# A change to a kernel

A Trainium2 kernel in Tile. Each change is traced through the code before it is run; then its result is given, and at the end why.

## The inputs

From the reference program:

~~~python
D_MODEL = 1024
BATCH = 1
SEQ = 256
DEPTH = 1
D_MIX = D_MODEL
ATT_WIDTH = D_MIX // 2
RET_WIDTH = D_MIX - ATT_WIDTH
ATT_HEADS = 8
ATT_KV_HEADS = 2
ATT_HEAD_DIM = ATT_WIDTH // ATT_HEADS
IDX_HEADS = 4
IDX_DIM = 64
TOPK_MAX = 256
Q_BLOCK = 128
RET_HEADS = 4
RET_HEAD_DIM = RET_WIDTH // RET_HEADS
RET_CHUNK = 128
ROPE_BASE = 10000.0
N_BUCKETS = 32
MAX_DISTANCE = 128
N_EXPERTS = 32
TOP_K = 4
D_FF = D_MODEL
SWIGLU_ALPHA = 1.702
SWIGLU_LIMIT = 7.0
MOE_BLOCK = 256
LN_EPS = 1e-5
DN_ALPHA = (2 * DEPTH) ** 0.25
DN_BETA = (8 * DEPTH) ** -0.25
IN_SPLITS = (ATT_WIDTH, ATT_KV_HEADS * ATT_HEAD_DIM, ATT_KV_HEADS * ATT_HEAD_DIM,
             IDX_HEADS * IDX_DIM, IDX_DIM, IDX_HEADS,
             RET_WIDTH, RET_WIDTH, RET_WIDTH, RET_WIDTH)
D_IN = sum(IN_SPLITS)
kernel_name = "dsa_retention_hybrid_moe_deepnorm"
_drawn_inputs = setup_inputs
def setup_inputs(seed: int = 0) -> dict:
    key = jax.random.key(seed)
    ks = jax.random.split(key, 20)
    f32 = jnp.float32
    D = D_MODEL
    nrm = lambda k, s: jax.random.normal(k, s, f32)
    col_scale = np.ones((D_IN,), np.float32)
    offs = np.concatenate([[0], np.cumsum(IN_SPLITS)])
    for j in (2, 8):
        col_scale[offs[j]:offs[j + 1]] = DN_BETA
    w_in = nrm(ks[3], (DEPTH, D, D_IN)) * D ** -0.5 * jnp.asarray(col_scale)
    return {
        "x": nrm(ks[0], (BATCH, SEQ, D)),
        "c": nrm(ks[1], (BATCH, D)),
        "rel_bias": nrm(ks[2], (N_BUCKETS, ATT_HEADS)) * 0.5,
        "w_ada": nrm(ks[4], (DEPTH, D, 6 * D)) * D ** -0.5 * 0.2,
        "b_ada": nrm(ks[5], (DEPTH, 6 * D)) * 0.01,
        "w_in": w_in,
        "ret_norm_g": 1.0 + 0.05 * nrm(ks[6], (DEPTH, RET_WIDTH)),
        "w_out": nrm(ks[7], (DEPTH, D_MIX, D)) * D_MIX ** -0.5 * DN_BETA,
        "ln1_g": 1.0 + 0.05 * nrm(ks[8], (DEPTH, D)),
        "ln1_b": 0.01 * nrm(ks[9], (DEPTH, D)),
        "w_router": nrm(ks[10], (DEPTH, D, N_EXPERTS)) * D ** -0.5,
        "b_router": 0.01 * nrm(ks[11], (DEPTH, N_EXPERTS)),
        "w_gate_up": nrm(ks[12], (DEPTH, N_EXPERTS, D, 2 * D_FF)) * D ** -0.5 * DN_BETA,
        "b_gate_up": 0.01 * nrm(ks[13], (DEPTH, N_EXPERTS, 2 * D_FF)),
        "w_down": nrm(ks[14], (DEPTH, N_EXPERTS, D_FF, D)) * D_FF ** -0.5 * DN_BETA,
        "b_down": 0.01 * nrm(ks[15], (DEPTH, N_EXPERTS, D)),
        "ln2_g": 1.0 + 0.05 * nrm(ks[16], (DEPTH, D)),
        "ln2_b": 0.01 * nrm(ks[17], (DEPTH, D)),
    }
def setup_inputs(seed=0):
    import zlib
    import numpy as np
    out = dict(_drawn_inputs(seed))
    spreads = {}
    factors = {'b_ada': 4.021,
     'ret_norm_g': 4.169,
     'ln1_b': 4.172,
     'b_router': 7.644,
     'b_gate_up': 25.749,
     'b_down': 8.0,
     'ln2_b': 5.761,
     'rel_bias': 2.757}
    for name, (base, spread) in spreads.items():
        noise = np.random.default_rng([zlib.crc32(name.encode()), seed]).standard_normal(out[name].shape)
        drawn = base * np.exp(spread * noise) if base else spread * noise
        out[name] = __import__('jax').numpy.asarray(drawn.astype(out[name].dtype))
    for name, factor in factors.items():
        out[name] = (out[name] * factor).astype(out[name].dtype)
    return out
~~~

## The kernel

This version passes the check below. Parts that the changes do not touch are left out, as marked.

~~~python
import math
from contextlib import ExitStack
import numpy as np
import concourse.bass as bass
import concourse.tile as tile
from concourse import mybir
F32 = mybir.dt.float32
F32R = mybir.dt.float32r
I32 = mybir.dt.int32
AF = mybir.ActivationFunctionType
OP = mybir.AluOpType
AX = mybir.AxisListType
SEQ, D, H = 256, 1024, 8
E, FF, CAP = 32, 1024, 64
LIMIT = CAP
NEG, PICKED, PAD = -1.0e30, -3.0e38, 3.0e38
ALPHA = 2.0 ** 0.25
EPS = 1e-5
RING = 6
DBG = None
MODS = 2
SPLIT = 192
def constants():
    f = np.float32
    i = np.arange(128)
    ident = np.eye(128, dtype=f)
    flip = ident[::-1].copy()
    below = (i[:, None] < i[None, :]).astype(f)
    acausal = np.where(i[None, :] > i[:, None], f(NEG), f(0))
    inv = (f(1.0) / (f(10000.0) ** (np.arange(0, 128, 2, dtype=f) / f(128)))).astype(f)
    ang = (np.arange(SEQ, dtype=f)[:, None] * inv[None, :]).astype(f).T
    cos = np.concatenate([np.cos(ang), np.cos(ang)]).astype(f)
    sin = np.concatenate([np.sin(ang), -np.sin(ang)]).astype(f)
    cst = np.concatenate([ident, flip, below, acausal, cos, sin], 1)
    u = 255 - np.arange(384)
    n = np.maximum(u, 0)
    nf = np.maximum(n, 1).astype(f)
    large = 16 + (np.log(nf / f(16)) / f(math.log(8.0)) * f(16)).astype(np.int32)
    bucket = np.where(n < 16, n, np.minimum(large, 31))
    hot = np.zeros((33, 384), f)
    hot[bucket, np.arange(384)] = 1
    hot[:, u < 0] = 0
    hot[32, u < 0] = 1
    lg = np.log(1.0 - 2.0 ** (-5.0 - np.arange(4)))
    dec = np.zeros((1, 4 * 384))
    for h in range(4):
        dec[0, h * 384:h * 384 + 256] = np.exp(lg[h] * np.arange(256)) * 128 ** -0.5
        dec[0, h * 384 + 256:(h + 1) * 384] = np.exp(-lg[h] * i)
    return {"cst": cst.astype(f), "hot": hot, "dec": dec.astype(f)}
def layer(ctx, tc, t, out):
    nc = tc.nc
    V, A, G, T = nc.vector, nc.scalar, nc.gpsimd, nc.tensor
    keep = ctx.enter_context(tc.tile_pool(name="keep", bufs=1))
    ring = ctx.enter_context(tc.tile_pool(name="ring", bufs=RING))
    psum = ctx.enter_context(tc.tile_pool(name="psum", bufs=2, space=bass.MemoryType.PSUM))
    dram = ctx.enter_context(tc.tile_pool(name="dram", bufs=1, space=bass.MemoryType.DRAM))
    pre = ExitStack()
    wk = pre.enter_context(tc.tile_pool(name="wk", bufs=1))
    def dbg(name, ap):
        if DBG is not None and name in DBG:
            nc.gpsimd.dma_start(out=DBG[name], in_=ap)
    def ps(tag, shape=(128, 512), name=None):
        return psum.tile(list(shape), F32, name=name or "ps_" + tag, tag=tag, bufs=4 if tag == "g" else 2)
    def mm(o, l, r, start=True, stop=True):
        T.matmul(o, l, r, start=start, stop=stop)
    def sb(name, *shape, pool=None, dt=F32, bufs=1, tag=None):
        return (pool or wk).tile(list(shape), dt, name=name, tag=tag or name, bufs=bufs)
    load = nc.sync.dma_start
    small = A.dma_start
    def spare(name, i, dt=F32):
        return ring.tile([128, 2048], dt, name=name, tag=f"x{i}", bufs=1)
    def rtile():
        return ring.tile([128, 2048], F32, name="w", tag="w", bufs=RING)
    scr7 = spare("scr7", 7).rearrange("p (i c) -> p i c", i=4)
    scr8, scr9, scr10 = spare("scr8", 8), spare("scr9", 9), spare("scr10", 10)
    scr6 = spare("scr6", 6)
    ident = sb("ident", 128, 128, pool=keep)
    small(out=ident, in_=t["cst"][:, 0:128])
    c8 = sb("c8", 8, 128)
    small(out=c8, in_=t["c"].rearrange("o (k p) -> (o k) p", p=128))
# ... lines 81 to 87 left out
    slots = sb("slots", 128, CAP, pool=keep)
    G.iota(slots, pattern=[[1, CAP]], base=1, channel_multiplier=0, allow_small_or_imprecise_dtypes=True)
    if LIMIT < CAP:
        G.memset(slots[:, LIMIT:], -1.0)
# ... lines 92 to 95 left out
    pc = ps("t")
    T.transpose(pc[:, 0:8], sg, ident[0:8, 0:8])
    cT = sb("cT", 128, 8, 32)
    V.tensor_copy(cT, pc[:, 0:8, None].to_broadcast([128, 8, 32]))
    mods, b_ada = {}, {}
    def mod_bias(part):
        b_ada[part] = sb("b_ada", 128, 512)
        G.memset(b_ada[part], 0.0)
        small(out=b_ada[part][0:128:32], in_=t["b_ada"][0, part * 2048:(part + 1) * 2048].rearrange("(a b) -> a b", b=512))
    def mod_step(part, k):
        if k == 0:
            mods[part] = ps("s", name="pm")
        pm = mods[part]
        w = rtile()
        load(out=w, in_=t["w_ada"][0, k * 128:(k + 1) * 128, part * 2048:(part + 1) * 2048])
        for j in range(4):
            mm(pm[32 * j:32 * j + 32], cT[:, k], w[:, j * 512:(j + 1) * 512], k == 0, k == 7)
    def mod_row(part):
        row = sb("modrow", 128, 512, pool=keep)
        V.tensor_add(row, mods[part], b_ada[part])
        return row
    def mod_cols(row, lo, n):
        pt = ps("t", (128, 4, 128), name="pmt")
        for b in range(4):
            T.transpose(pt[:, b], row[:, b * 128:(b + 1) * 128], ident)
        col = sb(f"mc{lo}{n}", 128, n, 4, bufs=2)
        V.tensor_copy(col, pt.rearrange("p b (j q) -> p j b q", q=32)[:, lo:lo + n, :, 0])
        return col
    def bcast_row(dst, row, j, add):
        pb = ps("t", name="pb")
        mm(pb, ident[:, 32 * j:32 * j + 1].to_broadcast([128, 128]), row)
        V.tensor_scalar(dst, pb, add, None, op0=OP.add)
    mod_bias(0)
# ... lines 129 to 132 left out
    fd = dram.tile([8, 384], F32, name="fd")
    nc.gpsimd.dma_start(out=fd, in_=f8)
    hank = sb("hank", 128, H, 256, tag="k8a")
    fap = fd[:]
    nc.gpsimd.dma_start(out=hank, in_=bass.AP(tensor=fap.tensor, offset=fap.offset, ap=[[1, 128], [384, H], [1, 256]]))
    dec = scr9[0:1, 0:1536]
    small(out=dec, in_=t["dec"])
# ... lines 140 to 156 left out
    pb = ps("t")
    T.transpose(pb[:, 0:16], ln8, ident[0:16, 0:16])
    A.activation(lnc, pb[:, 0:16], AF.Copy)
    cst = sb("cst", 128, 896)
# ... lines 161 to 171 left out
    for b in range(8):
        if b % 2 == 0:
            xT.append(ps("g", (128, 2, 256), name="xT"))
        for s in range(2):
            T.transpose(xT[b // 2][:, b % 2, s * 128:(s + 1) * 128], xn[s][:, b * 128:(b + 1) * 128], ident)
    bias = sb("bias", 128, H, 256, pool=keep, tag="nn")
    for h in range(0, H, 2):
        pb = ps("t", (128, 2, 256), name="pbias")
        mm(pb, flip, hank[:, h:h + 2])
        A.activation(bias[:, h:h + 2], pb, AF.Copy)
    row = mod_row(0)
    ca = mod_cols(row, 0, 4)
    sha = ca[:, 0:2].rearrange("p a b -> p (a b)")
    sc1 = sb("sc1", 128, 8)
    V.tensor_scalar(sc1, ca[:, 2:4].rearrange("p a b -> p (a b)"), 1.0, None, op0=OP.add)
    hh = spare("hh", 0, F32R).rearrange("p (k t) -> p k t", k=8)
    hl = spare("hl", 1, F32R).rearrange("p (k t) -> p k t", k=8)
    for b in range(8):
        src = xT[b // 2][:, b % 2]
        if b % 2 == 0:
            f2 = sb("hfull", 128, 2, 256, bufs=2, tag="zT")
        f = f2[:, b % 2]
        A.activation(f, src, AF.Identity, bias=sha[:, b:b + 1], scale=sc1[:, b:b + 1])
        V.tensor_copy(hh[:, b], f)
        V.tensor_sub(hl[:, b], f, hh[:, b].bitcast(F32))
    queue = [(p, k) for p in (1, 2) for k in range(8)]
    def mod_next(n=1):
        for p, k in queue[:n]:
            mod_step(p, k)
        del queue[:n]
    nsplit = [0]
    def split(w, views):
        i = nsplit[0]
        nsplit[0] += 1
        hi = spare("whi", 2 + 2 * (i % 2), F32R)
        lo = spare("wlo", 3 + 2 * (i % 2), F32R)
        for src, dst in views:
            A.activation(dst(hi), src, AF.Copy)
            (G if i % 4 == 3 and i < 13 else V).tensor_tensor(dst(lo), src, dst(hi).bitcast(F32), op=OP.subtract)
        return hi, lo
    def w_in(c0, n):
        w = rtile()
        wv = w[:, 0:8 * n].rearrange("p (k c) -> p k c", k=8)
        load(out=wv, in_=t["w_in"][0, :, c0:c0 + n].rearrange("(k p) c -> p k c", p=128))
        hi, lo = split(w, [(w[:, 0:8 * n], lambda d: d[:, 0:8 * n])])
        return [d[:, 0:8 * n].rearrange("p (k c) -> p k c", k=8) for d in (hi, lo)]
    def w_in_q(r):
        w = rtile()
        wv = w.rearrange("p (k g c) -> p k g c", k=8, g=2)
        for g in range(2):
            load(out=wv[:, :, g], in_=t["w_in"][0, :, 256 * g + 64 * r:256 * g + 64 * r + 128]
                 .rearrange("(k p) c -> p k c", p=128))
        hi, lo = split(w, [(wv[:, :, :, 64 * b:64 * b + 64],
                            lambda d, b=b: d.rearrange("p (b k g c) -> p b k g c", b=2, k=8, g=2)[:, b])
                           for b in range(2)])
        return [d.rearrange("p (b k c) -> p b k c", b=2, k=8) for d in (hi, lo)]
    def proj_t(po, w, c0, m):
        hi, lo = w
        for k in range(8):
            mm(po, hi[:, k, c0:c0 + m], hh[:, k], k == 0, False)
            mm(po, hi[:, k, c0:c0 + m], hl[:, k], False, False)
        for k in range(8):
            mm(po, lo[:, k, c0:c0 + m], hh[:, k], False, k == 7)
    def proj_n(po, w, s):
        hi, lo = w
        ss = slice(s * 128, (s + 1) * 128)
        for k in range(8):
            mm(po, hh[:, k, ss], hi[:, k], k == 0, False)
            mm(po, hl[:, k, ss], hi[:, k], False, False)
        for k in range(8):
            mm(po, hh[:, k, ss], lo[:, k], False, k == 7)
    w = w_in(1024, 68)
    pk = ps("g")
# ... lines 245 to 258 left out
    for s in range(2):
        T.transpose(pw[:, 4 * s:4 * s + 4], wiT[:, s * 128:(s + 1) * 128], ident[0:4, 0:4])
    wi = sb("wi", 128, 8)
    V.tensor_scalar(wi, pw[:, 0:8], 0.0625, None, op0=OP.mult)
    score = []
    for s in range(2):
# ... lines 265 to 286 left out
        V.tensor_scalar(sc, sc, PICKED, NEG, op0=OP.not_equal, op1=OP.mult)
    qaT = sb("qaT", 128, 4, 256, tag="k4a")
    for r in range(0, 4, 2):
        hi, lo = w_in_q(r)
# ... lines 291 to 309 left out
        for b2 in range(2):
# ... lines 311 to 323 left out
    def softmax(s, r):
        n = 128 * (s + 1)
        for g in range(2):
# ... lines 327 to 345 left out
            for b in range(2):
                for k in range(s + 1):
                    T.transpose(pp[:, b, k * 128:(k + 1) * 128], lg[:, b, k * 128:(k + 1) * 128], ident)
            c0 = 0 if s == 0 else 128
            A.activation(pt_[g][:, r:r + 2, c0:c0 + n], pp[:, :, 0:n], AF.Copy)
    qrT = rotary(rot[:, 0], 1092, 0)
# ... lines 352 to 376 left out
    for r in range(0, 4, 2):
        po = ps("g", (128, 2, 256), name="po")
        for b in range(2):
            for g in range(2):
                o = po[64 * g:64 * g + 64, b]
                mm(o, va[:, 0, 64 * g:64 * g + 64], pt_[g][:, r + b, 0:256], True, False)
                mm(o[:, 128:256], va[:, 1, 64 * g:64 * g + 64], pt_[g][:, r + b, 256:384], False, True)
        pos.append(po)
    at = scr9[:, 0:1536].rearrange("p (h c) -> p h c", h=4)
# ... lines 386 to 395 left out
    def cat(k, src):
        A.activation(ch[:, k:k + 2], src, AF.Copy)
        V.tensor_sub(cl[:, k:k + 2], src, ch[:, k:k + 2].bitcast(F32))
# ... lines 399 to 401 left out
    for s in range(2):
        po = ps("g", (128, 4, 128), name="po")
        for h in range(4):
            mm(po[:, h], at[:, h, s * 128:(s + 1) * 128], vr[:, 0, h * 128:(h + 1) * 128], True, s == 0)
            if s:
                mm(po[:, h], at[:, h, 256:384], vr[:, 1, h * 128:(h + 1) * 128], False, True)
        st = sb("st", 128, 4, 6, bufs=2)
        mv = sb("mv", 128, 4, 2, bufs=2)
        for h in range(4):
            V.bn_stats(st[:, h], po[:, h])
            V.bn_aggr(mv[:, h], st[:, h])
        sd = sb("sd", 128, 4, bufs=2)
        A.activation(sd, mv[:, :, 1], AF.Sqrt, bias=epsc)
        V.reciprocal(sd, sd)
        for h in range(4):
            V.tensor_scalar(rn[:, s, h * 128:(h + 1) * 128], po[:, h], mv[:, h, 0:1], sd[:, h:h + 1],
                            op0=OP.subtract, op1=OP.mult)
        V.tensor_mul(rn[:, s], rn[:, s], gr[:, s])
    nn = sb("nn", 128, 2, D, pool=keep, tag="nn")
# ... lines 421 to 433 left out
    for r in range(0, 4, 2):
        w = rtile()
        wv = w.rearrange("p (b c) -> p b c", b=2)
        for g in range(2):
# ... lines 438 to 440 left out
    for h in range(0, 4, 2):
        w = rtile()
        load(out=w.rearrange("p (b c) -> p b c", b=2), in_=t["w_out"][0, 512 + 128 * h:512 + 128 * (h + 2), :]
             .rearrange("(b p) c -> p b c", p=128))
# ... lines 445 to 461 left out
    w_ha = sb("w_ha", 128, 8, E)
    V.tensor_tensor(w_ha, w_rt, ha[:, :, None].to_broadcast([128, 8, E]), op=OP.mult)
    def out_proj(ks, s, j):
        ss, js = slice(s * 128, (s + 1) * 128), slice(j * 512, (j + 1) * 512)
        for k in ks:
            hi, lo = [d.rearrange("p (b c) -> p b c", b=2)[:, k % 2, js] for d in wos[k // 2]]
            mm(pz[s][j], ch[:, k, ss], hi, k == 0, False)
            mm(pz[s][j], cl[:, k, ss], hi, False, False)
            mm(pz[s][j], ch[:, k, ss], lo, False, k == 7)
    def out_all(k2):
        for s in range(2):
            for j in range(2):
                out_proj((2 * k2, 2 * k2 + 1), s, j)
    def split_wo(k2):
        wos.append(split(wo[k2], [(wo[k2], lambda d: d)]))
    pz = [[ps("g", name="pz") for _ in range(2)] for _ in range(2)]
    wos = []
# ... lines 479 to 481 left out
    for h in (0, 2):
        pp = ps("t", (128, 2, 256), name="pp")
        for b in range(2):
            for s in range(2):
                T.transpose(pp[:, b, s * 128:(s + 1) * 128], rn[:, s, (h + b) * 128:(h + b + 1) * 128], ident)
        cat(4 + h, pp)
    split_wo(2)
# ... lines 489 to 493 left out
    w_hb = sb("w_hb", 128, 8, E)
    V.tensor_tensor(w_hb, w_rt, hb[:, :, None].to_broadcast([128, 8, E]), op=OP.mult)
    V.tensor_reduce(part[:, 1], w_hb.rearrange("p k e -> p e k"), axis=AX.X, op=OP.add)
    pw = ps("s", (128, 2, 256), name="pw")
    mm(pw[:, 0, 0:E], ones, part[:, 0])
    mm(pw[:, 1, 0:E], ones, part[:, 1], True, False)
    mm(pw[:, 1, 0:E], ones[0:1, :], b_rt, False, True)
    sums = sb("sums", 128, 2, E)
    A.activation(sums, pw[:, :, 0:E], AF.Copy)
# ... lines 503 to 507 left out
    for s in range(2):
        st = sb("lst", 128, 2, 6, bufs=2)
        pr = ps("s")
        z = nn[:, s]
        for j in range(2):
            js = slice(j * 512, (j + 1) * 512)
            out_proj((6, 7), s, j)
            V.tensor_mul(z[:, js], pz[s][j], ga[:, js])
            V.scalar_tensor_tensor(z[:, js], xn[s][:, js], ALPHA, z[:, js], op0=OP.mult, op1=OP.add)
            pn = ps("t", (128, 4, 128), name="pn")
            for b in range(4):
                T.transpose(pn[:, b], z[:, j * 512 + b * 128:j * 512 + (b + 1) * 128], ident)
            zT = sb("zT", 128, 4, 128, bufs=2)
            A.activation(zT, pn, AF.Copy)
            V.bn_stats(st[:, j], z[:, js])
            for b in range(4):
                k = 4 * j + b
                mm(pr[:, 0:E], zT[:, b], w_ha[:, k], k == 0, k == 7)
        mv = sb("lmv", 128, 2, bufs=2)
        V.bn_aggr(mv, st)
        sd = sb("lsd", 128, 2, bufs=2)
        A.activation(sd[:, 0:1], mv[:, 1:2], AF.Sqrt, bias=epsc)
        V.reciprocal(sd[:, 0:1], sd[:, 0:1])
        V.tensor_scalar(sd[:, 1:2], mv[:, 0:1], -1.0, None, op0=OP.mult)
        lraw = sb("lraw", 128, E, bufs=2)
        V.scalar_tensor_tensor(lraw, sums[:, 0], sd[:, 1:2], pr[:, 0:E], op0=OP.mult, op1=OP.add)
        V.scalar_tensor_tensor(lgt[:, s, 4:36], lraw, sd[:, 0:1], sums[:, 1], op0=OP.mult, op1=OP.add)
        V.max(top[:, s], lgt[:, s])
        V.match_replace(rest[:, s], top[:, s], lgt[:, s], PICKED)
        V.tensor_scalar(msk[:, s], rest[:, s, 4:36], PICKED, None, op0=OP.is_equal)
        V.tensor_mul(sd[:, 1:2], sd[:, 0:1], sd[:, 1:2])
        A.activation(z, z, AF.Identity, bias=sd[:, 1:2], scale=sd[:, 0:1])
    dbg("nn", nn)
    prk = ps("s", (128, 2, 256), name="prk")
    mm(prk[:, 0, 0:E], below, msk[:, 0])
    mm(prk[:, 1, 0:E], ones, msk[:, 0], True, False)
    mm(prk[:, 1, 0:E], below, msk[:, 1], False, True)
    rk = sb("rk", 128, 2, E, pool=keep)
    V.scalar_tensor_tensor(rk, prk[:, :, 0:E], 1.0, msk, op0=OP.add, op1=OP.mult)
    gate = sb("gate", 128, 2, E, pool=keep)
    def finish_routing():
        nv0 = sb("nv0", 128, 2, pool=keep)
        den = sb("den", 128, 2, pool=keep)
        V.tensor_scalar(nv0, top[:, :, 4], -1.0, None, op0=OP.mult)
        for s in range(2):
            A.activation(gate[:, s], lgt[:, s, 4:36], AF.Exp, bias=nv0[:, s:s + 1], scale=1.0)
            V.scalar_tensor_tensor(gate[:, s], gate[:, s], 1.0, msk[:, s], op0=OP.mult, op1=OP.mult,
                                   accum_out=den[:, s:s + 1])
        V.reciprocal(den, den)
        for s in range(2):
            V.tensor_scalar(gate[:, s], gate[:, s], den[:, s:s + 1], None, op0=OP.mult)
        V.scalar_tensor_tensor(late, rk, float(LIMIT) + 0.5, gate, op0=OP.is_gt, op1=OP.mult)
        nc.gpsimd.dma_start(out=late_d.rearrange("(s p) e -> p s e", p=128), in_=late)
        most = sb("most", 128, 1, pool=keep)
        V.tensor_reduce(most, rk, axis=AX.XY, op=OP.max)
        pm = ps("s")
        T.transpose(pm[0:1, 0:128], most, ident)
        V.tensor_reduce(most[0:1], pm[0:1, 0:128], axis=AX.X, op=OP.max)
        V.tensor_scalar(over, most[0:1], float(LIMIT) + 0.5, None, op0=OP.is_gt)
    late = sb("late", 128, 2, E, pool=keep)
    late_d = dram.tile([256, E], F32, name="late_d")
    over = sb("over", 1, 1, pool=keep, dt=I32)
    gf = sb("gf", 128, D, pool=keep)
    pre.close()
    mk = ctx.enter_context(tc.tile_pool(name="mk", bufs=2))
    acc = mk.tile([128, 2, D], F32, name="acc", bufs=1)
    def half_row(r, i, j, scale):
        pb = ps("s", name="pb")
        mm(pb, ident[64:72, 64 + 2 * i + j:65 + 2 * i + j].to_broadcast([8, 128]), rows_[64:72])
        A.activation(r[:, j * 512:(j + 1) * 512], pb, AF.Copy, scale=scale)
    def rows(i, scale):
        r = mk.tile([128, D], F32, name="lnrow", tag="y", bufs=3)
        for j in range(2):
            half_row(r, i, j, scale)
        return r
    def residual():
        g, b = rows(0, ALPHA), rows(1, ALPHA)
        for s in range(2):
            G.tensor_mul(acc[:, s], nn[:, s], g)
            G.tensor_add(acc[:, s], acc[:, s], b)
    nslot = [0]
    def slot():
        i = nslot[0] % (RING + 11)
        nslot[0] += 1
        return rtile() if i < RING else spare("w", (0, 1, 8, 7, 9, 6, 10, 2, 3, 4, 5)[i - RING])
    def load_up(e):
        ws = []
        for k in range(8):
            w = slot()
            load(out=w, in_=t["w_gate_up"][0, e, k * 128:(k + 1) * 128, :])
            ws.append(w)
        return ws
    def load_down(e):
        ws = []
        for i in range(4):
            w = slot().rearrange("p (j c) -> p j c", j=2)
            load(out=w, in_=down_rows(e, i))
            ws.append(w)
        return ws
    def load_down_last(e):
        ws = [slot().rearrange("p (j c) -> p j c", j=2) for _ in range(4)]
        for c in range(2):
            cs = slice(c * 512, (c + 1) * 512)
            for i in range(4):
                for js in ((slice(0, 1), slice(1, 2)) if c == 1 and i == 3 else (slice(0, 2),)):
                    load(out=ws[i][:, js, cs], in_=down_rows(e, i)[:, js, cs])
        return ws
    def down_rows(e, i):
        return t["w_down"][0, e, i * 256:(i + 1) * 256, :].rearrange("(p j) c -> p j c", j=2)
    def dispatch(pair):
        e = 2 * pair
        oh = mk.tile([128, 2, 2, CAP], F32, name="oh")
# ... lines 620 to 622 left out
        xe = mk.tile([128, 8, 128], F32, name="xe")
        for b4 in range(0, 8, 4):
# ... lines 625 to 630 left out
            for b in range(4):
                i = b4 + b
                if b % 2 == 0:
                    V.tensor_scalar(xe[:, i], pg[:, b], ha[:, i:i + 1], hb[:, i:i + 1], op0=OP.mult, op1=OP.add)
                else:
                    A.activation(xe[:, i], pg[:, b], AF.Identity, bias=hb[:, i:i + 1], scale=ha[:, i:i + 1])
        return xe, oh
    def weigh(pair, oh):
        e = 2 * pair
        for s in range(2):
            V.tensor_tensor(oh[:, s], oh[:, s], gate[:, s, e:e + 2, None].to_broadcast([128, 2, CAP]), op=OP.mult)
        po = ps("t", name="pohT")
        for s in range(2):
            T.transpose(po[:, s * 128:(s + 1) * 128], oh[:, s].rearrange("p e c -> p (e c)"), ident)
        ohT = mk.tile([128, 256], F32, name="ohT")
        A.activation(ohT, po[:, 0:256], AF.Copy)
        return ohT
    def swiglu(act, pg, pu):
        g = mk.tile([128, 512], F32, name="sw_g")
        s = mk.tile([128, 512], F32, name="sw_s", bufs=1)
        u = mk.tile([128, 512], F32, name="sw_u")
        V.tensor_scalar(g, pg, 7.0, None, op0=OP.min)
        A.activation(s, g, AF.Sigmoid, scale=1.702)
        V.tensor_scalar(u, pu, 7.0, -7.0, op0=OP.min, op1=OP.max)
        V.tensor_mul(g, g, s)
        V.scalar_tensor_tensor(act, u, 1.0, g, op0=OP.add, op1=OP.mult)
    def up(e, xe, ws, between=()):
        pg, pu = ps("g", name="pgate"), ps("g", name="pup")
        x0 = (e % 2) * CAP
        for q, p_ in ((0, pg), (2, pu)):
            for c in range(2):
                r = 4 * e + q + c
                mm(p_[64 * c:64 * c + 64], ident[:, r:r + 1].to_broadcast([128, CAP]), b_gu, True, False)
        for k in range(8):
            w = ws[k]
            for q, p_ in ((0, pg), (2, pu)):
                for c in range(2):
                    mm(p_[64 * c:64 * c + 64], xe[:, k, x0:x0 + CAP], w[:, (q + c) * 512:(q + c + 1) * 512],
                       False, k == 7)
            if k in between:
                between[k]()
        act = mk.tile([128, 512], F32, name="act")
        swiglu(act, pg, pu)
        return act
    def act_t(act, aT):
        pa = ps("t", (128, 4, 128), name="pact")
        for i in range(2):
            for j in range(2):
                T.transpose(pa[:, 2 * i + j], act[:, 256 * i + j:256 * i + j + 255:2], ident)
        A.activation(aT, pa, AF.Copy)
        return aT
    def down_bias(py, e):
        for c in range(2):
            r = 2 * e + c
            mm(py[64 * c:64 * c + 64], ident[0:64, r:r + 1].to_broadcast([64, CAP]), b_dn, True, False)
    def down_part(py, aT, w, i):
        for j in range(2):
            a = aT[:, 2 * (i % 2) + j, 64 * (i // 2):64 * (i // 2) + 64]
            for c in range(2):
                mm(py[64 * c:64 * c + 64], a, w[:, j, c * 512:(c + 1) * 512], False, i == 3 and j == 1)
    def down_out(py, e, y):
        o = (e % 2) * CAP
        for c in range(2):
            V.tensor_mul(y[o:o + CAP, c], py[64 * c:64 * c + 64], gf[64 * c:64 * c + 64, c * 512:(c + 1) * 512])
    def down(e, act, y, ws):
        aT = act_t(act, mk.tile([128, 4, 128], F32, name="aT"))
        py = ps("s", name="py")
        down_bias(py, e)
        for i in range(4):
            down_part(py, aT, ws[i], i)
        down_out(py, e, y)
    def scatter(y, ohT):
        for s in range(2):
            for c in range(2):
                p_ = ps("s", name="psc")
                mm(p_, ohT[:, s * 128:(s + 1) * 128], y[:, c])
                o = acc[:, s, c * 512:(c + 1) * 512]
                V.tensor_add(o, o, p_)
    def overflow():
        with tc.For_i(0, E) as e:
            bgd = rows_[96:102]
            nc.sync.dma_start(out=bgd[0:4], in_=t["b_gate_up"][0, bass.ds(e, 1), :].rearrange("e (a b) -> (e a) b", b=512))
            nc.sync.dma_start(out=bgd[4:6], in_=t["b_down"][0, bass.ds(e, 1), :].rearrange("e (a b) -> (e a) b", b=512))
            gc = mk.tile([128, 2], F32, name="ov_gc", bufs=1)
            nc.sync.dma_start(out=gc, in_=late_d.rearrange("(s p) e -> p s e", p=128)[:, :, bass.ds(e, 1)]
                              .rearrange("p s e -> p (s e)"))
            for s in range(2):
                h2T = mk.tile([128, 8, 128], F32, name="h2T", tag="y", bufs=3)
                wt = spare("w", 9).rearrange("p (h c) -> p h c", h=2)
                for b4 in range(0, 8, 4):
                    pn = ps("t", (128, 4, 128), name="pn")
                    for b in range(4):
                        i = b4 + b
                        T.transpose(pn[:, b], nn[:, s, i * 128:(i + 1) * 128], ident)
                        V.tensor_scalar(h2T[:, i], pn[:, b], ha[:, i:i + 1], hb[:, i:i + 1], op0=OP.mult, op1=OP.add)
                p4 = [ps("g", name="ov_p") for _ in range(4)]
                for k in range(8):
                    for h in range(2):
                        w = wt[:, h]
                        nc.sync.dma_start(out=w, in_=t["w_gate_up"][0, bass.ds(e, 1), k * 128:(k + 1) * 128,
                                                                    h * 1024:(h + 1) * 1024].rearrange("e p c -> p (e c)"))
                        for q in range(2):
                            mm(p4[2 * h + q], h2T[:, k], w[:, q * 512:(q + 1) * 512], k == 0, False)
                for q in range(4):
                    mm(p4[q], ident[96:102, 96 + q:97 + q].to_broadcast([6, 128]), bgd, False, True)
                act = mk.tile([128, 2, 512], F32, name="ov_act", tag="y", bufs=3)
                aTs = mk.tile([128, 2, 4, 128], F32, name="ov_aT", tag="y", bufs=3)
                for c in range(2):
                    swiglu(act[:, c], p4[c], p4[2 + c])
                    act_t(act[:, c], aTs[:, c])
                py = [ps("s", name="py") for _ in range(2)]
                for i in range(4):
                    for j in range(2):
                        w = wt[:, j]
                        nc.sync.dma_start(out=w, in_=t["w_down"][0, bass.ds(e, 1), i * 256:(i + 1) * 256, :]
                                          .rearrange("e (p j) c -> p (e j) c", j=2)[:, j])
                        for c in range(2):
                            mm(py[c], aTs[:, i // 2, 2 * (i % 2) + j], w[:, c * 512:(c + 1) * 512],
                               i == 0 and j == 0, False)
                for c in range(2):
                    mm(py[c], ident[96:102, 100 + c:101 + c].to_broadcast([6, 128]), bgd, False, True)
                    tm = mk.tile([128, 512], F32, name="sw_g")
                    V.tensor_mul(tm, py[c], gf[:, c * 512:(c + 1) * 512])
                    o = acc[:, s, c * 512:(c + 1) * 512]
                    V.scalar_tensor_tensor(o, tm, gc[:, s:s + 1], o, op0=OP.mult, op1=OP.add)
    xe, oh = dispatch(0)
    for j in range(2):
        bcast_row(gf[:, j * 512:(j + 1) * 512], rowc, 2 + j, 1.0)
    finish_routing()
    ohT = weigh(0, oh)
    acts, ys = {}, {}
    for e in range(E - 1):
        wu = load_up(e)
        wd = load_down(e - 1) if e else None
        if e % 2 == 0:
            y = mk.tile([128, 2, 512], F32, name="y", bufs=3) if e < E - 2 else None
        acts[e] = up(e, xe, wu), y, ohT
        if e == 0:
            residual()
        if e % 2 == 1:
            xe, oh = dispatch(e // 2 + 1)
            ohT = weigh(e // 2 + 1, oh)
        if e:
            a, yp, op = acts.pop(e - 1)
            down(e - 1, a, yp, wd)
            if e % 2 == 0:
                scatter(yp, op)
    wu = load_up(E - 1)
    wd = load_down(E - 2)
    wl = load_down_last(E - 1)
    act, _, ohT = acts.pop(E - 2)
    r = nc.values_load(over[0:1, 0:1], min_val=0, max_val=1)
    with tc.If(r > 0):
        overflow()
    ctx.enter_context(tc.manual_schedule())
    st = [mk.tile([128, 2, 6], F32, name="fst") for _ in range(2)]
    mv = mk.tile([128, 2, 2], F32, name="fmv")
    sd = mk.tile([128, 2, 2], F32, name="fsd")
    qs = [slice(64 * q, 64 * q + 64) for q in range(2)]
    halves = [slice(0, 512), slice(512, 1024)]
    def quarter(c, q):
        return slice(c * 512 + q * 256, c * 512 + q * 256 + 256)
    def last_bias(c):
        py = ps("s", name="py")
        row = 2 * (E - 1) + c
        for q in range(2):
            mm(py[qs[q], 0:256], ident[0:64, row:row + 1].to_broadcast([64, CAP]), b_dn[:, quarter(0, q)], True, False)
        return py
    def last_part(c, i):
        for j in range(2):
            for q in range(2):
                mm(pl[c][qs[q], 0:256], aT[1][:, 2 * (i % 2) + j, 64 * (i // 2):64 * (i // 2) + 64],
                   wl[i][:, j, quarter(c, q)], False, i == 3 and j == 1)
    def last_out(c):
        for q in range(2):
            V.tensor_mul(y[CAP:, c, quarter(0, q)], pl[c][qs[q], 0:256], gf[qs[q], quarter(c, q)])
    p1 = [[None] * 2, [None] * 2]
    def x1_acc(s, c):
        p1[s][c] = ps("g", name="p1")
        mm(p1[s][c], ident, acc[:, s, halves[c]], True, False)
    def x1_scatter(s, c):
        mm(p1[s][c], ohT[:, s * 128:(s + 1) * 128], y[:, c], False, True)
        V.bn_stats(st[s][:, c], p1[s][c])
    def norm(s, c, lo=0, hi=512):
        o, cs = acc[:, s, c * 512 + lo:c * 512 + hi], slice(c * 512 + lo, c * 512 + hi)
        V.scalar_tensor_tensor(o, p1[s][c][:, lo:hi], mv[:, s, 0:1], g2[:, cs], op0=OP.subtract, op1=OP.mult)
        V.scalar_tensor_tensor(o, o, sd[:, s, 0:1], b2[:, cs], op0=OP.mult, op1=OP.add)
    def norm_pool(s, c, lo=0, hi=512):
        o, cs = acc[:, s, c * 512 + lo:c * 512 + hi], slice(c * 512 + lo, c * 512 + hi)
        A.activation(o, p1[s][c][:, lo:hi], AF.Identity, bias=sd[:, s, 1:2], scale=sd[:, s, 0:1])
        G.tensor_mul(o, o, g2[:, cs])
        G.tensor_add(o, o, b2[:, cs])
    def spread(s):
        V.reciprocal(sd[:, s, 0:1], sd[:, s, 0:1])
        V.scalar_tensor_tensor(sd[:, s, 1:2], mv[:, s, 0:1], -1.0, sd[:, s, 0:1], op0=OP.mult, op1=OP.mult)
    def store(s, c, queue):
        queue.dma_start(out=out[0, s * 128:(s + 1) * 128, halves[c]], in_=acc[:, s, halves[c]])
    y = mk.tile([128, 2, 512], F32, name="y", bufs=3)
    g2, b2 = [mk.tile([128, D], F32, name="lnrow", tag="y", bufs=3) for _ in range(2)]
    aT = [mk.tile([128, 4, 128], F32, name="aT") for _ in range(2)]
    act_t(act, aT[0])
    act = up(E - 1, xe, wu, {1: lambda: half_row(g2, 2, 0, 1.0), 2: lambda: half_row(g2, 2, 1, 1.0),
                             3: lambda: half_row(b2, 3, 0, 1.0), 4: lambda: half_row(b2, 3, 1, 1.0),
                             5: lambda: x1_acc(0, 1), 6: lambda: x1_acc(1, 1)})
    py = ps("s", name="py")
    down_bias(py, E - 2)
    for i in range(4):
        down_part(py, aT[0], wd[i], i)
        if i == 0:
            act_t(act, aT[1])
        elif i < 3:
            x1_acc(i - 1, 0)
    down_out(py, E - 2, y)
    pl = [last_bias(0)]
    for i in range(4):
        last_part(0, i)
        if i == 2:
            pl.append(last_bias(1))
    last_out(0)
    last_part(1, 0)
    for s in range(2):
        x1_scatter(s, 0)
        last_part(1, 1 + s)
    last_part(1, 3)
    last_out(1)
    x1_scatter(0, 1)
    V.bn_aggr(mv[:, 0], st[0])
    A.activation(sd[:, 0, 0:1], mv[:, 0, 1:2], AF.Sqrt, bias=epsc)
    x1_scatter(1, 1)
    spread(0)
    norm_pool(0, 0)
    V.bn_aggr(mv[:, 1], st[1])
    A.activation(sd[:, 1, 0:1], mv[:, 1, 1:2], AF.Sqrt, bias=epsc)
    norm(0, 1)
    store(0, 1, nc.sync)
    spread(1)
    norm_pool(1, 0, 0, SPLIT)
    norm(1, 0, SPLIT)
    norm(1, 1)
    store(0, 0, nc.scalar)
    store(1, 0, nc.scalar)
    store(1, 1, nc.sync)
_INS = ["x", "c", "rel_bias", "w_ada", "b_ada", "w_in", "ret_norm_g", "w_out", "ln1_g", "ln1_b", "w_router",
        "b_router", "w_gate_up", "b_gate_up", "w_down", "b_down", "ln2_g", "ln2_b"]
def kernel(**inputs):
    import concourse.bacc as bacc
    from concourse.bass_utils import run_bass_kernel_spmd
    nc = bacc.Bacc("TRN2", target_bir_lowering=False, num_devices=1)
    arrays = {f"in_{n}": np.ascontiguousarray(inputs[n]) for n in _INS}
    arrays.update({f"in_{n}": a for n, a in constants().items()})
    aps = {n[3:]: nc.dram_tensor(n, a.shape, mybir.dt.from_np(a.dtype), kind="ExternalInput").ap()
           for n, a in arrays.items()}
    out = nc.dram_tensor("out_0", (1, SEQ, D), F32, kind="ExternalOutput").ap()
    with tile.TileContext(nc) as tc:
        with ExitStack() as ctx:
            layer(ctx, tc, aps, out)
    r = run_bass_kernel_spmd(nc, [arrays], core_ids=[0])
    return r.results[0]["out_0"]
~~~

## The check

Each version is built for the chip and then run in the instruction-level simulator with its race detector on. The run must end, and the outputs must be finite and agree with the reference within bounds. A version can fail by a data race, a semaphore race, a deadlock, NaN or inf, wrong values, a read of memory that it has not written, or a refusal by the build. The simulator fills memory that was never written with NaN and refuses most reads of bytes that still belong to an earlier tile. Tile gives a tile its slot at its first write; tiles of one tag take their slots in the order in which the code first writes them, while other ready work may be reordered; a deadlock over slots is found when the kernel is built.

## Change 1, to the kernel above

~~~diff
--- before.py
+++ after.py
@@ -20,6 +20,7 @@
 DBG = None
 MODS = 2
 SPLIT = 192
+ROUNDS = 20
 def constants():
     f = np.float32
     i = np.arange(128)
@@ -587,9 +588,14 @@
             G.tensor_add(acc[:, s], acc[:, s], b)
     nslot = [0]
     def slot():
-        i = nslot[0] % (RING + 11)
+        i = nslot[0]
         nslot[0] += 1
-        return rtile() if i < RING else spare("w", (0, 1, 8, 7, 9, 6, 10, 2, 3, 4, 5)[i - RING])
+        order = ("w",) * RING + (0, 1, 8, 7, 9, 6, 10, 2, 3, 4, 5)
+        if i < ROUNDS * len(order):
+            x = order[i % len(order)]
+        else:
+            x = [x for x in order if x != 10][(i - ROUNDS * len(order)) % (len(order) - 1)]
+        return rtile() if x == "w" else spare("w", x)
     def load_up(e):
         ws = []
         for k in range(8):
@@ -654,7 +660,7 @@
         V.tensor_scalar(u, pu, 7.0, -7.0, op0=OP.min, op1=OP.max)
         V.tensor_mul(g, g, s)
         V.scalar_tensor_tensor(act, u, 1.0, g, op0=OP.add, op1=OP.mult)
-    def up(e, xe, ws, between=()):
+    def up(e, xe, ws):
         pg, pu = ps("g", name="pgate"), ps("g", name="pup")
         x0 = (e % 2) * CAP
         for q, p_ in ((0, pg), (2, pu)):
@@ -667,8 +673,6 @@
                 for c in range(2):
                     mm(p_[64 * c:64 * c + 64], xe[:, k, x0:x0 + CAP], w[:, (q + c) * 512:(q + c + 1) * 512],
                        False, k == 7)
-            if k in between:
-                between[k]()
         act = mk.tile([128, 512], F32, name="act")
         swiglu(act, pg, pu)
         return act
@@ -716,7 +720,7 @@
                               .rearrange("p s e -> p (s e)"))
             for s in range(2):
                 h2T = mk.tile([128, 8, 128], F32, name="h2T", tag="y", bufs=3)
-                wt = spare("w", 9).rearrange("p (h c) -> p h c", h=2)
+                wt = mk.tile([128, 2, 512], F32, name="ov_w", tag="y", bufs=3)
                 for b4 in range(0, 8, 4):
                     pn = ps("t", (128, 4, 128), name="pn")
                     for b in range(4):
@@ -725,28 +729,27 @@
                         V.tensor_scalar(h2T[:, i], pn[:, b], ha[:, i:i + 1], hb[:, i:i + 1], op0=OP.mult, op1=OP.add)
                 p4 = [ps("g", name="ov_p") for _ in range(4)]
                 for k in range(8):
-                    for h in range(2):
-                        w = wt[:, h]
+                    for q in range(4):
+                        w = wt[:, q % 2]
                         nc.sync.dma_start(out=w, in_=t["w_gate_up"][0, bass.ds(e, 1), k * 128:(k + 1) * 128,
-                                                                    h * 1024:(h + 1) * 1024].rearrange("e p c -> p (e c)"))
-                        for q in range(2):
-                            mm(p4[2 * h + q], h2T[:, k], w[:, q * 512:(q + 1) * 512], k == 0, False)
+                                                                    q * 512:(q + 1) * 512].rearrange("e p c -> p (e c)"))
+                        mm(p4[q], h2T[:, k], w, k == 0, False)
                 for q in range(4):
                     mm(p4[q], ident[96:102, 96 + q:97 + q].to_broadcast([6, 128]), bgd, False, True)
                 act = mk.tile([128, 2, 512], F32, name="ov_act", tag="y", bufs=3)
-                aTs = mk.tile([128, 2, 4, 128], F32, name="ov_aT", tag="y", bufs=3)
                 for c in range(2):
                     swiglu(act[:, c], p4[c], p4[2 + c])
-                    act_t(act[:, c], aTs[:, c])
+                    act_t(act[:, c], act[:, c].rearrange("p (i c) -> p i c", i=4))
                 py = [ps("s", name="py") for _ in range(2)]
                 for i in range(4):
                     for j in range(2):
-                        w = wt[:, j]
-                        nc.sync.dma_start(out=w, in_=t["w_down"][0, bass.ds(e, 1), i * 256:(i + 1) * 256, :]
-                                          .rearrange("e (p j) c -> p (e j) c", j=2)[:, j])
+                        a = act[:, i // 2, 128 * (2 * (i % 2) + j):128 * (2 * (i % 2) + j) + 128]
                         for c in range(2):
-                            mm(py[c], aTs[:, i // 2, 2 * (i % 2) + j], w[:, c * 512:(c + 1) * 512],
-                               i == 0 and j == 0, False)
+                            w = wt[:, c]
+                            nc.sync.dma_start(out=w, in_=t["w_down"][0, bass.ds(e, 1), i * 256:(i + 1) * 256,
+                                                                     c * 512:(c + 1) * 512]
+                                              .rearrange("e (p j) c -> p (e j) c", j=2)[:, j])
+                            mm(py[c], a, w, i == 0 and j == 0, False)
                 for c in range(2):
                     mm(py[c], ident[96:102, 100 + c:101 + c].to_broadcast([6, 128]), bgd, False, True)
                     tm = mk.tile([128, 512], F32, name="sw_g")
@@ -760,6 +763,11 @@
     ohT = weigh(0, oh)
     acts, ys = {}, {}
     for e in range(E - 1):
+        if e == E - 4:
+            ln2 = spare("ln2", 10).rearrange("p (i c) -> p i c", i=2)
+            g2, b2 = ln2[:, 0], ln2[:, 1]
+            for i in range(4):
+                half_row(ln2[:, i // 2], 2 + i // 2, i % 2, 1.0)
         wu = load_up(e)
         wd = load_down(e - 1) if e else None
         if e % 2 == 0:
@@ -804,20 +812,27 @@
     def last_out(c):
         for q in range(2):
             V.tensor_mul(y[CAP:, c, quarter(0, q)], pl[c][qs[q], 0:256], gf[qs[q], quarter(c, q)])
-    p1 = [[None] * 2, [None] * 2]
-    def x1_acc(s, c):
-        p1[s][c] = ps("g", name="p1")
-        mm(p1[s][c], ident, acc[:, s, halves[c]], True, False)
+    p1 = [None, None]
+    def x1(s, c):
+        return p1[s] if c else acc[:, s, halves[0]]
+    def x1_acc(s):
+        p1[s] = ps("g", name="p1")
+        mm(p1[s], ident, acc[:, s, halves[1]], True, False)
     def x1_scatter(s, c):
-        mm(p1[s][c], ohT[:, s * 128:(s + 1) * 128], y[:, c], False, True)
-        V.bn_stats(st[s][:, c], p1[s][c])
+        if c:
+            mm(p1[s], ohT[:, s * 128:(s + 1) * 128], y[:, 1], False, True)
+        else:
+            p0 = ps("g", name="p0")
+            mm(p0, ohT[:, s * 128:(s + 1) * 128], y[:, 0])
+            V.tensor_add(x1(s, 0), x1(s, 0), p0)
+        V.bn_stats(st[s][:, c], x1(s, c))
     def norm(s, c, lo=0, hi=512):
         o, cs = acc[:, s, c * 512 + lo:c * 512 + hi], slice(c * 512 + lo, c * 512 + hi)
-        V.scalar_tensor_tensor(o, p1[s][c][:, lo:hi], mv[:, s, 0:1], g2[:, cs], op0=OP.subtract, op1=OP.mult)
+        V.scalar_tensor_tensor(o, x1(s, c)[:, lo:hi], mv[:, s, 0:1], g2[:, cs], op0=OP.subtract, op1=OP.mult)
         V.scalar_tensor_tensor(o, o, sd[:, s, 0:1], b2[:, cs], op0=OP.mult, op1=OP.add)
     def norm_pool(s, c, lo=0, hi=512):
         o, cs = acc[:, s, c * 512 + lo:c * 512 + hi], slice(c * 512 + lo, c * 512 + hi)
-        A.activation(o, p1[s][c][:, lo:hi], AF.Identity, bias=sd[:, s, 1:2], scale=sd[:, s, 0:1])
+        A.activation(o, x1(s, c)[:, lo:hi], AF.Identity, bias=sd[:, s, 1:2], scale=sd[:, s, 0:1])
         G.tensor_mul(o, o, g2[:, cs])
         G.tensor_add(o, o, b2[:, cs])
     def spread(s):
@@ -826,12 +841,9 @@
     def store(s, c, queue):
         queue.dma_start(out=out[0, s * 128:(s + 1) * 128, halves[c]], in_=acc[:, s, halves[c]])
     y = mk.tile([128, 2, 512], F32, name="y", bufs=3)
-    g2, b2 = [mk.tile([128, D], F32, name="lnrow", tag="y", bufs=3) for _ in range(2)]
     aT = [mk.tile([128, 4, 128], F32, name="aT") for _ in range(2)]
     act_t(act, aT[0])
-    act = up(E - 1, xe, wu, {1: lambda: half_row(g2, 2, 0, 1.0), 2: lambda: half_row(g2, 2, 1, 1.0),
-                             3: lambda: half_row(b2, 3, 0, 1.0), 4: lambda: half_row(b2, 3, 1, 1.0),
-                             5: lambda: x1_acc(0, 1), 6: lambda: x1_acc(1, 1)})
+    act = up(E - 1, xe, wu)
     py = ps("s", name="py")
     down_bias(py, E - 2)
     for i in range(4):
@@ -839,7 +851,7 @@
         if i == 0:
             act_t(act, aT[1])
         elif i < 3:
-            x1_acc(i - 1, 0)
+            x1_acc(i - 1)
     down_out(py, E - 2, y)
     pl = [last_bias(0)]
     for i in range(4):
@@ -865,11 +877,11 @@
     store(0, 1, nc.sync)
     spread(1)
     norm_pool(1, 0, 0, SPLIT)
-    norm(1, 0, SPLIT)
     norm(1, 1)
     store(0, 0, nc.scalar)
+    store(1, 1, nc.sync)
+    norm(1, 0, SPLIT)
     store(1, 0, nc.scalar)
-    store(1, 1, nc.sync)
 _INS = ["x", "c", "rel_bias", "w_ada", "b_ada", "w_in", "ret_norm_g", "w_out", "ln1_g", "ln1_b", "w_router",
         "b_router", "w_gate_up", "b_gate_up", "w_down", "b_down", "ln2_g", "ln2_b"]
 def kernel(**inputs):
~~~

### Trace

1. The diff, hunk by hunk.
 - `ROUNDS = 20` is added as a module constant.
 - `slot()` counts `i` without a modulus. Below `ROUNDS * 17` it takes `order[i % 17]`; from there on it cycles over the 16 entries without tag x10.
 - `up()` loses `between` and its calls.
 - `overflow()`: `wt` moves from tag x9 to tag `y` as [128, 2, 512]. The up loads become 512-wide over `q`, `aTs` goes away, `act_t` writes in place, and down loads go per `(j, c)`.
 - Expert loop: at `e == E - 4`, `ln2` is taken on tag x10 (bufs=1), and four `half_row` calls fill `g2` and `b2` through PSUM tag `s`.
 - Tail: `p1` shrinks to one bank per `s`, for half 1. Half 0 is added into `acc` through `p0` (tag `g`). The `lnrow` tiles of the tail go, and `norm`/`norm_pool` read `x1(s, c)`.
 - Tail order: `x1_acc(i - 1)` takes one argument; `norm(1, 0, SPLIT)` and `store(1, 1)` change places.

2. The table in `slot()`. `order` has RING + 11 = 17 entries. Positions 0 to 5 are "w"; 6 is tag 0, 7 is 1, 8 is 8, 9 is 7, 10 is 9, 11 is 6, 12 is 10, and 13 to 16 are 2, 3, 4, 5. The first trips (i = 0 to 16) give the same tags as the old expression. The limit is 20 * 17 = 340, so x10 is chosen whenever i % 17 == 12 and i < 340. The last such i is 19 * 17 + 12 = 335. From 340 the index restarts at "w" over 16 entries, none of them x10.

3. Where each call falls. `load_up` takes 8 slots and `load_down` takes 4, the latter only from e = 1. Before trip e the count is 8e + 4(e - 1) for e >= 1.
 - e = 1: 8. e = 14: 112 + 52 = 164.
 - e = 28: 224 + 108 = 332. e = 29: 344. e = 30: 356.
 - After the loop: 248 + 120 = 368; the tail then takes 8 + 4 + 4, ending at 384.
 The printed `dispatch`, `weigh`, `up` and `down` show no `slot()` call; the hidden lines of `dispatch` are partly unseen.

4. The `ln2` hunk at e = 28 (`E - 4` = 28). The code takes `spare("ln2", 10)`, and the first `half_row` writes it by `A.activation(r[:, j * 512:(j + 1) * 512], pb, AF.Copy, scale=scale)`. The earlier x10 tile is i = 318 (318 % 17 = 12). Trip 26 begins at 208 + 100 = 308, and its `load_up` covers 308 to 315, so `load_down(25)` covers 316 to 319. That tile is read in `down(25)` at e = 26, before e = 28 in the code. Taking the slot for `ln2` therefore closes cleanly.

5. Is x10 asked for again while `ln2` lives? After the hunk, `wu = load_up(e)` of the same trip takes i = 332 to 339. i % 17 runs 9 to 16, so the tags are 7, 9, 6, 10, 2, 3, 4, 5. The fourth, i = 335, is tag x10, and 335 < 340, so the skip does not apply yet. The skip begins with i = 340, the first slot of `load_down(27)`. The fill stands in front of one more x10 weight tile.

6. Can that tile have the slot? Tag x10 has bufs=1. Tiles of a tag are first written in code order: `ln2` by `half_row`, then `w` of i = 335 by its DMA. That DMA needs `ln2` released. The release waits on every accessor of `ln2`, and the last are in the tail: `G.tensor_mul(o, o, g2[:, cs])`, `G.tensor_add(o, o, b2[:, cs])`, and the `g2`/`b2` operands of `norm`.

7. Do those readers depend on the tile of i = 335? It is `wu[3]` of expert 28. `up(28)` reads it at k = 3 in `xe[:, k, ...]` times `w[...]`. Its result goes through `acts[28]` to `down(28, ...)` at e = 29 into `y`, then `scatter(yp, op)` at e = 30 into `acc`. The tail norms read sums of `acc`. So the chain is: load of 335 waits for the release of `ln2`; the release waits for the norms; the norms wait for `acc`; `acc` waits for `up(28)`; and `up(28)` waits for load 335. The cycle is closed on every schedule, since the order of first writes within a tag is fixed. Moving the load ahead of `half_row` is not open to the scheduler.

8. PSUM in the tail. Tag `g` has four banks. `pgate` and `pup` of the last `up` are followed by `p1[0]`, `p1[1]`, then `p0` twice. The two `p0` tiles take the banks of `pgate` and `pup`, which `swiglu` has finished reading. No more than four are live. For tag `s`, `py`, `pl[0]` and `pl[1]` rotate over two; `pl[1]` comes after `down_out`, which reads `py`. This part holds.

9. Values in the tail. For half 1, `p1[s]` is opened by the identity matmul with start and closed by the scatter matmul, as the PSUM page of the Trainium skill asks of a group. For half 0, `p0` is a single started and stopped matmul, and `V.tensor_add` has one PSUM input. `norm_pool(0, 0)` runs in place on `acc` after `bn_stats` read it. Columns 0 to 191 and 192 to 511 of `acc[:, 1, 0:512]` are disjoint, and `store(1, 0)` still follows both. No fault appears.

10. The overflow body. Tag `y` carries `h2T`, `wt` and `act` per pass: three tiles for three buffers, each 4096 bytes. The pair tile for e = 30 is None and the y of pair 14 was scattered at e = 30, so none is held. `act_t` in place: four transposes read `act[:, c]` into PSUM before the one copy back. The slice `128 * (2 * (i % 2) + j)` names the same block that `aTs` held. The w_down half `c` of `wt` is rewritten only after its matmul, ordered by Tile. This closes.

11. Weighing. One fault was found and it is certain: with `ROUNDS = 20`, slot 335 still lands on x10 after `ln2` has taken that tag's only buffer at trip 28, and `ln2` is held to the end of the kernel. The other places trace clean. The forecast is a deadlock over slots, found when the kernel is built, before any value is computed.

Verdict before the run: it deadlocks (chance of passing: 3 in 100).

### Result

The version deadlocked.

~~~text
DeadlockException: Deadlock detected!
Tile pgate_5506 (needed by I-5508, InstMatmult from kernel.py::66) is waiting for a slot of tag 'g' of pool 'psum' (bufs=4); all of that tag's slots are held by pgate_5259, pgate_5370, pup_5260, pup_5371.
Tile w_5240 (needed by I-5241, InstDMACopy from kernel.py::603) is waiting for a slot of tag 'x10' of pool 'ring' (bufs=1); all of that tag's slots are held by ln2_5221.
Tile w_5362 (needed by I-5363, InstDMACopy from kernel.py::610) is waiting for a slot of tag 'x2' of pool 'ring' (bufs=1); all of that tag's slots are held by w_5242.
Tile w_5364 (needed by I-5365, InstDMACopy from kernel.py::610) is waiting for a slot of tag 'x3' of pool 'ring' (bufs=1); all of that tag's slots are held by w_5244.
Tile w_5366 (needed by I-5367, InstDMACopy from kernel.py::610) is waiting for a slot of tag 'x4' of pool 'ring' (bufs=1); all of that tag's slots are held by w_5246.
Tile w_5368 (needed by I-5369, InstDMACopy from kernel.py::610) is waiting for a slot of tag 'x5' of pool 'ring' (bufs=1); all of that tag's slots are held by w_5248.
Tile w_5601 (needed by I-5602, InstDMACopy from kernel.py::603) is waiting for a slot of tag 'w' (without tag= or offset=, a tile's tag is its name) of pool 'ring' (bufs=6); all of that tag's slots are held by w_5482, w_5484, w_5486, w_5488, w_5490, w_5492.
Tile w_5613 (needed by I-5614, InstDMACopy from kernel.py::610) is waiting for a slot of tag 'x0' of pool 'ring' (bufs=1); all of that tag's slots are held by w_5494.
Tile w_5615 (needed by I-5616, InstDMACopy from kernel.py::610) is waiting for a slot of tag 'x1' of pool 'ring' (bufs=1); all of that tag's slots are held by w_5496.
Tile w_5617 (needed by I-5621, InstDMACopy from kernel.py::619) is waiting for a slot of tag 'x8' of pool 'ring' (bufs=1); all of that tag's slots are held by w_5498.
[cut]
~~~

## Trying a fix

Steps 5 to 7 found it: w_5240, waiting for tag 'x10' held by ln2_5221, is slot 335, wu[3] of expert 28. The pgate_5506 and x2 waits follow; the message is cut. ROUNDS = 20 must end before 335 but keep 318.

~~~diff
--- before.py
+++ after.py
@@ -21,5 +21,5 @@
 MODS = 2
 SPLIT = 192
-ROUNDS = 20
+ROUNDS = 19
 def constants():
     f = np.float32
~~~

With 19 rounds the limit is 323, so slot 318, read in down(25), is the last weight tile on x10 and ln2 then keeps that tag. From 323 any 16 consecutive slots are distinct buffers, which matches the 16 tiles of the tail, 368 to 383; a trip takes 12. No space is added. The remaining risk is a fault in the rebuilt tail or overflow body that the deadlock hid; both trace clean, so it weighs little. Chance of passing: 90 in 100.

The patched version passed the check.

The run confirms that with a limit of 323 the build closes and the check passes; the patched version was not run on a chip. The patch removes the fault: no slot after `ln2` is given tag x10. It gives up one round of rotation over 17 buffers. "but keep 318" is too strong: `ROUNDS = 18` leaves 301 as the last x10 slot, also before `ln2`. Filling `ln2` at `e == E - 3`, after `up(28)`, is another place by the code.

## Why change 1 failed

The deciding rule comes from the stated check: tiles of one tag are first written in code order. On a one-buffer tag a later tile therefore waits until the earlier one is released, and the build deadlocks when that release depends on the later tile's data.

Before the change, x10 carried weight tiles through the expert loop and once in the tail, each read in the trip or the tail that loads it, and the `lnrow` tiles of `g2` and `b2` lay on tag `y` in the tail. No buffer of the weight rotation was held to the end of the kernel.

On a chip. The build stops while the instructions are being ordered, so no program exists and nothing reaches a chip.

The trace in hindsight. The forecast was right, and steps 5 to 7 decided it. Step 1 is wrong about the tail order: `norm(1, 0, SPLIT)` and `store(1, 1)` do not change places. `store(1, 1, nc.sync)` moves ahead of `store(1, 0, nc.scalar)`, and `norm(1, 0, SPLIT)` moves to stand between them. Nothing in the verdict rests on this. The counts 332, 335, 340, 318 and 368 recount correctly. Step 3 left the hidden lines of `dispatch` open; the message's waits fit the count with no hidden `slot()` call. Steps 8 to 10 found no second fault, and the patched version, which keeps those lines, passed. Whether its run entered `overflow()` is not shown, so the values of step 10 stay a reading of the code.

To carry over. When a long-lived tile takes over a one-buffer tag from a rotating allocator, count the allocator's calls at that point and check that the last index given that tag comes before the new tile's first write in code order, or that the new tile can be released without the data of any tile that takes the tag after it.
